# A change to a kernel

A Trainium2 kernel in raw Bass. Each change is traced through the code before it is run; then its result is given, and at the end why.

## The inputs

From the reference program:

~~~python
D_MODEL = 1024
BATCH = 1
SEQ = 512
DEPTH = 2
N_MIXERS = 2
Q_BLOCK = 128
NORM_EPS = 1e-6
FOX_HEADS = 16
FOX_HEAD_DIM = D_MODEL // FOX_HEADS
FOX_WIDTH = FOX_HEADS * FOX_HEAD_DIM
MLA_HEADS = 16
MLA_NOPE_DIM = 64
MLA_ROPE_DIM = 32
MLA_V_DIM = 64
MLA_Q_RANK = 384
MLA_KV_RANK = 256
ROPE_BASE = 10000.0
D_FF = 2816
CONV_WIDTH = 3
N_FOX_LAYERS = (DEPTH + 1) // 2
N_MLA_LAYERS = DEPTH // 2
kernel_name = 'hybrid_fox_mla_convffn_adaln'
_drawn_inputs = setup_inputs
def setup_inputs(seed: int = 0) -> dict:
    key = jax.random.key(seed)
    ks = jax.random.split(key, 20)
    D = D_MODEL
    nrm = jax.random.normal
    f32 = jnp.float32
    x = nrm(ks[0], (BATCH, SEQ, D), f32)
    c = nrm(ks[1], (BATCH, D), f32)
    ada_w = nrm(ks[2], (DEPTH, 2, D, 3 * D), f32) * D ** -0.5
    ada_b = 0.02 * nrm(ks[3], (DEPTH, 2, 3 * D), f32)
    fox_w_in = nrm(ks[4], (N_FOX_LAYERS, D, 3 * FOX_WIDTH + FOX_HEADS), f32) * D ** -0.5
    fox_w_in = fox_w_in.at[..., 3 * FOX_WIDTH:].multiply(0.1)
    fox_b_f = jnp.linspace(2.0, 6.0, FOX_HEADS, dtype=f32)[None, :] + 0.1 * nrm(ks[5], (N_FOX_LAYERS, FOX_HEADS), f32)
    fox_w_o = nrm(ks[6], (N_FOX_LAYERS, FOX_WIDTH, D), f32) * FOX_WIDTH ** -0.5
    mla_w_a = nrm(ks[7], (N_MLA_LAYERS, D, MLA_Q_RANK + MLA_KV_RANK + MLA_ROPE_DIM), f32) * D ** -0.5
    mla_g_q = 1.0 + 0.02 * nrm(ks[8], (N_MLA_LAYERS, MLA_Q_RANK), f32)
    mla_g_kv = 1.0 + 0.02 * nrm(ks[9], (N_MLA_LAYERS, MLA_KV_RANK), f32)
    mla_w_uq = nrm(ks[10], (N_MLA_LAYERS, MLA_Q_RANK, MLA_HEADS * (MLA_NOPE_DIM + MLA_ROPE_DIM)), f32) * MLA_Q_RANK ** -0.5
    mla_w_ukv = nrm(ks[11], (N_MLA_LAYERS, MLA_KV_RANK, MLA_HEADS * (MLA_NOPE_DIM + MLA_V_DIM)), f32) * MLA_KV_RANK ** -0.5
    mla_w_o = nrm(ks[12], (N_MLA_LAYERS, MLA_HEADS * MLA_V_DIM, D), f32) * (MLA_HEADS * MLA_V_DIM) ** -0.5
    ffn_w_in = nrm(ks[13], (DEPTH, D, 2 * D_FF), f32) * D ** -0.5
    ffn_conv_w = nrm(ks[14], (DEPTH, CONV_WIDTH, 2 * D_FF), f32) * CONV_WIDTH ** -0.5
    ffn_conv_b = 0.02 * nrm(ks[15], (DEPTH, 2 * D_FF), f32)
    ffn_w_out = nrm(ks[16], (DEPTH, D_FF, D), f32) * D_FF ** -0.5
    final_g = 1.0 + 0.02 * nrm(ks[17], (D,), f32)
    return {'x': x, 'c': c, 'ada_w': ada_w, 'ada_b': ada_b,
            'fox_w_in': fox_w_in, 'fox_b_f': fox_b_f, 'fox_w_o': fox_w_o,
            'mla_w_a': mla_w_a, 'mla_g_q': mla_g_q, 'mla_g_kv': mla_g_kv,
            'mla_w_uq': mla_w_uq, 'mla_w_ukv': mla_w_ukv, 'mla_w_o': mla_w_o,
            'ffn_w_in': ffn_w_in, 'ffn_conv_w': ffn_conv_w, 'ffn_conv_b': ffn_conv_b,
            'ffn_w_out': ffn_w_out, 'final_g': final_g}
def setup_inputs(seed=0):
    import zlib
    import numpy as np
    out = dict(_drawn_inputs(seed))
    spreads = {}
    factors = {'mla_g_q': 8.0, 'mla_g_kv': 8.0, 'ffn_conv_b': 3.645, 'final_g': 2.886}
    for name, (base, spread) in spreads.items():
        noise = np.random.default_rng([zlib.crc32(name.encode()), seed]).standard_normal(out[name].shape)
        drawn = base * np.exp(spread * noise) if base else spread * noise
        out[name] = jnp.asarray(drawn.astype(out[name].dtype))
    for name, factor in factors.items():
        out[name] = (out[name] * factor).astype(out[name].dtype)
    return out
~~~

## The kernel

This version passes the check below. Parts that the changes do not touch are left out, as marked.

~~~python
from contextlib import ExitStack
import numpy as np
import concourse.bass as bass
from concourse import mybir
F32 = mybir.dt.float32
F32R = mybir.dt.float32r
BF16 = mybir.dt.bfloat16
ALU = mybir.AluOpType
ACT = mybir.ActivationFunctionType
AX = mybir.AxisListType
P = 128
D = 1024
DT = D // P
S = 512
QB = S // P
HEADS = 16
HD = 64
PAIRS = HEADS // 2
ROPE = 32
MQ = HD + ROPE
QR, KVR = 384, 256
QRT, KVRT = QR // P, KVR // P
FF = 2816
# ... lines 24 to 26 left out
MODT = 3 * DT
# ... lines 28 to 31 left out
C_FOX = 0
C_FOXO = C_FOX + 3 * PAIRS
C_UP0 = C_FOXO + DT
C_DOWN0 = C_UP0 + 2 * FFT
C_MA = C_DOWN0 + 3 * DT
C_KR = C_MA + QRT + KVRT
C_V = C_KR + 1
C_MLA = C_V + 2
C_MLAO = C_MLA + 3 * PAIRS
# ... lines 41 to 48 left out
T_MA = T_DOWN0 + DT
T_KR = T_MA + QRT + KVRT
# ... lines 51 to 61 left out
N_CKV, N_CQ, N_FINAL = 3, 4, 6
# ... lines 63 to 68 left out
FIRST = ((D, 2 * P), (D + 2 * P, 2 * P), (D + 4 * P, 4 * P), (0, 4 * P), (4 * P, 4 * P))
# ... lines 70 to 74 left out
ADA_END = tuple(sum(DT // GK if is_gate else DT for is_gate, _ in ADA_GROUPS[:n + 1])
                for n in range(len(ADA_GROUPS)))
ADA_OUT = {4: ADA_END[1]}
# ... lines 78 to 82 left out
UP_SUM = {10: 2, 26: 3, 42: 4}
DOWN_SUM = {8: 5, 16: 6}
LAST_FILL = (0, 4, 8, 11, 14, 17, 19, 20, 21, 22, 24, 33)
# ... lines 86 to 92 stand in the diff
ADA_RAW = ADA_END[1] - 1
U0 = {1: 0, 2: DT, 5: 2 * DT}
U_MOD = {1: 1, 2: 2, 5: 3}
SUM_OPS = 4
# ... lines 97 to 99 left out
V_GF = V_B + SUBS * MODT
V_GQ = V_GF + DT
V_GKV = V_GQ + QRT
# ... lines 103 to 105 left out
def chunk_k(n):
    if C_MLA <= n < C_MLAO:
        return (QRT, QRT, KVRT)[(n - C_MLA) % 3]
# ... lines 109 to 112 left out
def slot_loads(n):
    if n == C_KR:
        return 3
# ... lines 116 to 123 stand in the diff
          mla_w_uq, mla_w_ukv, mla_w_o, ffn_w_in, ffn_conv_w, ffn_conv_b, ffn_w_out, final_g,
          rope, out):
    with ExitStack() as ctx:
        def sb(name, shape, dt):
            return ctx.enter_context(nc.sbuf_tensor(name, shape, dt))
        def sem(name):
            return ctx.enter_context(nc.semaphore(name))
        xT = sb("xT", [P, DT, S], F32)
        with nc.sbuf_tensor("first_scale", [P, 2 * DT * S], F32) as room:
            first_scale = room
        with nc.sbuf_tensor("below_mid", [P, 3 * DT * S], F32):
            with nc.sbuf_tensor("mid", [P, 14 * S], F32) as room:
                mid = room
        with nc.sbuf_tensor("below", [P, 2 * DT * S + FFT * S + DT * S], F32):
            with nc.sbuf_tensor("soft", [P, 14 * S], F32) as room:
                soft = room
        hh = sb("hh", [P, DT, S], F32R)
        hl = sb("hl", [P, DT, S], F32R)
        gh = sb("gh", [P, FFT * S], F32R)
        gl = sb("gl", [P, FFT * S], F32R)
        raw = sb("raw", [P, 2, DT, P], F32)
        wh = sb("wh", [P, 2, DT, P], F32R)
        wl = sb("wl", [P, 2, DT, P], F32R)
        tmp = sb("tmp", [P, 6, S], F32)
# ... lines 148 to 178 left out
        PJ = [bank(f"pj{i}") for i in range(2)]
        SC = [bank(f"sc{i}") for i in range(2)]
        TR = [bank(f"tr{i}") for i in range(2)]
        OV = [bank(f"ov{i}") for i in range(2)]
        def tile(g, t):
            return g[:, t * S:(t + 1) * S] if isinstance(t, int) else g[:, bass.ds(t * S, S)]
        def u_tile(n, m, high):
            if n == 2:
                g = hh if high else hl
                return g[:, m, :] if isinstance(m, int) else g[:, bass.ds(m, 1), :]
            return tile(gh if high else gl, m + DT)
        def first_u(kt, high):
# ... lines 191 to 199 stand in the diff
                return tile(gh if high else gl, kt)
            return (hh if high else hl)[:, kt, :]
        shift_w = diag[:, 0:2 * P].rearrange("p (s q) -> p s q", q=P)
# ... lines 203 to 212 left out
        def pt32(h, b):
            o, step = (b * P, S) if h == 0 else ((QB - b) * S, S + P)
# ... lines 215 to 223 left out
        def v_tile(k):
            c0 = (DT * (k // QB) + QRT + k % QB) * S
            return first_scale[:, c0:c0 + S]
        def v_head(t, h, kb):
            v, at = divmod((2 * t + h) * HD, S)
# ... lines 229 to 259 left out
        raw_in = [sem(f"raw_in{i}") for i in range(2)]
        first_in = [sem(f"first_in{i}") for i in range(2)]
        w_hi = sem("w_hi")
        w_lo = sem("w_lo")
        mm = sem("mm")
        ev_a = sem("ev_a")
        ev_d = sem("ev_d")
# ... lines 267 to 325 left out
        cn_pre = sem("cn_pre")
        cn_hi = sem("cn_hi")
        cn_lo = sem("cn_lo")
# ... lines 329 to 340 left out
        o_hi = sem("o_hi")
        o_lo = sem("o_lo")
        kr = sem("kr")
# ... lines 344 to 349 stand in the diff
        silu_s = sem("silu_s")
        gate_s = sem("gate_s")
        g_hi = sem("g_hi")
# ... lines 353 to 364 left out
        def first_w(b):
            n = FIRST[b][1]
            if b < FIRST_SCALES:
                at = DT * (FIRST[b][0] - D)
# ... lines 369 to 393 left out
        def _(sp):
            vec = stage[:, 0, :]
            for src, r0, n in ((c.rearrange("b (t q) -> (b t) q", q=P), V_C, DT),
# ... lines 397 to 400 left out
                sp.dma_start(vec[r0:r0 + n, :], src).then_inc(vec_in, 16)
            for t in range(QB):
                sp.dma_start(xs[t], x[0, t * P:(t + 1) * P, :]).then_inc(x_in[t], 16)
            def slot_free(n):
                if not isinstance(n, int) or n >= 2:
                    sp.wait_ge(w_hi, n - 1)
                    sp.wait_ge(w_lo, n - 1)
            def ada_load(p):
# ... lines 409 to 416 left out
                if not is_gate:
                    to, src = ada_w_sb[:, p % 2, :], w[g * P:(g + 1) * P, 0:2 * D]
                else:
                    k0 = g * GK * P
                    to = ada_tiles(p)
                    src = w[k0:k0 + GK * P, 2 * D:3 * D].rearrange("(t p) n -> p t n", p=P)
                sp.dma_start(to, src).then_inc(ada_in[p % 2], 16)
            def rows_out(n):
                is_gate, k = ADA_GROUPS[n]
                if is_gate:
# ... lines 427 to 429 left out
                    to, row, done = mod_in[:, 2 * DT:MODT], row_g, gate_cols
                else:
# ... lines 432 to 434 left out
                    to, row, done = mod_in[:, 0:2 * DT], row_w, ada_cols
# ... lines 436 to 440 left out
            def load(n0, kt, src, c0=0, c1=P):
                sp.dma_start(raw[:, n0 % 2, 0:kt, c0:c1], src.rearrange("(t p) n -> p t n", p=P)
                             ).then_inc(raw_in[n0 % 2], 16)
# ... lines 444 to 447 left out
            for b in range(BLOCKS):
                c0, n = FIRST[b]
# ... lines 450 to 480 left out
            for i in range((PAIRS - 2) // 2):
                for j in range(6):
                    n = C_FOX + 6 * i + 6 + j
                    c0 = (j % 3) * D + (2 * i + 2 + j // 3) * P
# ... lines 485 to 495 left out
            def mlp(l):
                def up(i, j):
                    slot_free(i * 2 + (C_UP[l] + j))
                    c0 = i * P + j * FF
# ... lines 500 to 541 left out
            for j in range(QRT + KVRT):
                c0 = QR + j * P if j < KVRT else (j - KVRT) * P
# ... lines 544 to 548 left out
            load(C_KR, DT, mla_w_a[0][:, r0:r0 + ROPE // 2], MQ + ROPE // 2, P)
            uq, ukv = mla_w_uq[0], mla_w_ukv[0]
            for v in range(2):
                slot_free(C_V + v)
                for kt in range(KVRT):
                    sp.dma_start(raw[:, (C_V + v) % 2, QB * kt:QB * kt + QB, :].rearrange("p a (b n) -> p (a b) n", n=HD),
                                 ukv[kt * P:(kt + 1) * P, v * D:(v + 1) * D].rearrange("p (h n) -> p h n", n=P)[:, :, HD:P]
                                 ).then_inc(raw_in[(C_V + v) % 2], 16)
            for t in range(PAIRS):
                n = C_MLA + 3 * t
                slot_free(n)
# ... lines 560 to 571 stand in the diff
                    load(n + 2, KVRT, ukv[:, c0:c0 + HD], h * HD, (h + 1) * HD)
            dense(C_MLAO, mla_w_o[0])
            mlp(1)
            for f in range(2):
                for t in range(QB):
                    sp.wait_ge(fin_e if t % 2 else fin_d, 2 * f + t // 2 + 1)
                    sp.dma_start(out[0, t * P:(t + 1) * P, f * S:(f + 1) * S], xs[t][:, f * S:(f + 1) * S]
                                 ).then_inc(out_s, 16)
            sp.wait_ge(out_s, 16 * 2 * QB)
        @block.gpsimd
        def _(pool):
# ... lines 583 to 598 left out
            for part, row0 in enumerate((0, 32, HD + 1, HD + 33)):
                pool.wait_ge(pc, 7 + part)
# ... lines 601 to 603 left out
            def shift_sum(n0, side, k):
                c0 = 2 * SUM_OPS * (k - 1) + side * SUM_OPS
                prod = tmp[:, 4:6, :].rearrange("p a (j q) -> p (a j) q", q=P)
                pool.wait_ge(raw_in[n0 % 2], landed(n0, 0, 0))
                if c0:
                    pool.wait_ge(c_acc, c0)
# ... lines 610 to 612 left out
                for step, half in enumerate((4, 2, 1)):
                    pool.wait_ge(c_acc, c0 + step + 1)
                    pool.tensor_tensor(prod[:, 0:half, :] if half > 1 else shift_w[:, side:side + 1, :],
                                       prod[:, 0:half, :], prod[:, half:2 * half, :], ALU.add).then_inc(c_acc, 1)
            def late_norm(k, C):
                pool.wait_ge(mod_ok, k)
                if k != 2:
                    pool.wait_ge(mm, (C_FOXO if k == 1 else C_MLAO) + 1)
# ... lines 621 to 623 left out
            late_norm(2, C_MA)
            late_norm(3, C_UP1)
        @block.scalar
        def _(act):
            def split(n0, i=0, per=0):
                kt = chunk_k(n0)
# ... lines 630 to 640 stand in the diff
                if n in (N_CKV, N_CQ):
                    sqrt_table(n)
                act.wait_ge(mean, n)
                act.activation(stat[:, 0, :], OV[0][:, 0:QB], ACT.Sqrt, bias=eps[:, 0:1]).then_inc(dev, 1)
            def high(k, kt):
                act.wait_ge(pre, DT * k + kt + 1)
                act.activation(h_tile(k, kt, True), hpre[kt % 2] if k else first_pre(kt), ACT.Identity, bias=mod[:, k, kt:kt + 1]).then_inc(h_hi, 1)
            def z_take(j, n, C, T):
                act.wait_ge(c_acc, C_SUM[n] + 2 * SUM_OPS)
                act.wait_ge(mm, C + j + 1)
                act.activation(z_tile(j), PJ[(T + j) % 2][:, :], ACT.Copy).then_inc(z_t, 1)
            def modulated_late(k, n, C, T):
# ... lines 653 to 662 left out
                act.activation(shift_c[:, :], SC[1][:, 0:2], ACT.Copy).then_inc(c_s, 1)
# ... lines 664 to 667 left out
            def block_take(b):
# ... lines 669 to 671 left out
                act.activation(row_w[:, 0:FIRST[b][1]], block_psum(b), ACT.Copy).then_inc(block_sb, 1)
# ... lines 673 to 675 left out
            def first_z(j):
                act.wait_ge(mm, j + 1)
# ... lines 678 to 680 left out
            act.activation(cols[:, :], TR[0][:, 0:V_ROWS], ACT.Copy).then_inc(cols_r, 1)
# ... lines 682 to 685 left out
            for t in range(QB):
# ... lines 687 to 691 left out
                act.activation(xT[:, 0:4, t * P:(t + 1) * P], SC[0][:, :], ACT.Copy).then_inc(x_e, 1)
# ... lines 693 to 760 left out
            def mod_rows(k):
# ... lines 762 to 764 left out
                act.activation(row_w, (OV[1] if k == 1 else SC[0])[:, :], ACT.Copy).then_inc(row_sb, 1)
            def gate_rows(k):
# ... lines 767 to 769 left out
                act.activation(row_g, (SC[1] if k else OV[1])[:, 0:GW], ACT.Copy).then_inc(gate_sb, 1)
# ... lines 771 to 786 left out
            def pair_take(t, done=0):
                act.wait_ge(pv, t * 2 + (2 * done + 2))
                act.activation(tile(gh, t), OV[0][:, :], ACT.Copy).then_inc(o_hi, 1)
# ... lines 790 to 810 left out
            def split_after(n0, i, per, nxt):
                act.wait_ge(mm, i * per + (n0 + 1))
                if nxt is None:
                    split(n0 + 2, i, per)
                else:
                    split(nxt + n0 + 2)
            last = PAIRS // 2 - 1
            for i in range(last):
                for w in range(8):
                    fox_step(i, w, True, None)
                    if (i, w) == (2, 2):
# ... lines 822 to 827 stand in the diff
                for j in range(n):
                    act.wait_ge(cn_pre, done + j + 1)
                    act.activation(ckv_tile(gh, j) if n == KVRT else hh[:, j, :],
                                   z_tile(j) if n == KVRT else tmp[:, j, :], ACT.Copy).then_inc(cn_hi, 1)
            def residual(m, tile0, norm_n, j):
                act.wait_ge(ev_d, tile0 + 1)
                act.wait_ge(ssq_s, m + SSQ_END[norm_n - 1])
                src = xT[:, m, :] if isinstance(m, int) else xT[:, bass.ds(m, 1), :]
                act.activation(sqb[j % 2], src, ACT.Square).then_inc(ev_a, 1)
                if norm_n in U0:
# ... lines 838 to 840 left out
                    s1 = mod[:, k, DT + m:DT + m + 1] if isinstance(m, int) else mod[:, k, bass.ds(m + DT, 1)]
                    act.activation(u_tile(norm_n, m, True), src, ACT.Identity, scale=s1).then_inc(u_hi, 1)
            def dense(C, T, norm_n):
                if norm_n == 5:
                    act.wait_ge(mod_ok, U_MOD[norm_n])
                def step(i, j, nxt):
# ... lines 847 to 862 stand in the diff
                C, T = C_UP[l], T_UP[l]
                def pair(i, par, nxt):
                    m = i * 2 + par
                    for side, y in ((0, tmp[:, par, :]), (1, tmp[:, 2 + par, :])):
                        j = 2 * par + side
                        split_after(C + j, i, 4, nxt)
# ... lines 869 to 871 left out
                    act.wait_ge(ev_d, i * 4 + (T + 2 * par + 1))
# ... lines 873 to 888 left out
                act.wait_ge(ev_d, T + 3)
# ... lines 890 to 909 left out
                def down(i, nxt):
                    for j in range(6):
# ... lines 912 to 915 left out
                        if nxt is not None and C + nxt + j + 2 >= C_END:
                            act.wait_ge(mm, C + nxt + j + 1)
# ... lines 918 to 936 left out
            for j in range(QRT + KVRT):
                if j >= KVRT:
                    act.wait_ge(mm, C_MA + j + 1)
                    split(C_MA + j + 2)
                else:
                    if j == 0:
                        act.wait_ge(h_lo, DT * 3)
                    act.wait_ge(ev_d, T_MA + j + 1)
# ... lines 945 to 947 left out
                act.activation(tmp[:, 3, :], z_tile(j) if j < KVRT else PJ[(T_MA + j) % 2][:, :], ACT.Square
                               ).then_inc(ev_a, 1)
                if j == KVRT + 1:
# ... lines 951 to 960 stand in the diff
                    act.wait_ge(mm, C_V + v + 1)
                else:
                    act.wait_ge(v_mm, (QB - 1) * v + q + 1)
                act.activation(v_tile(k), PJ[(T_MLA + k) % 2][:, :], ACT.Copy).then_inc(v_ev, 1)
            def take_nope(t):
                act.wait_ge(mm, C_MLA + 3 * t + 1)
                act.activation(mla_tile(gh, 0, t), PJ[(T_MLA + 3 * t) % 2][:, :], ACT.Copy, scale=MLA_SCALE
                               ).then_inc(ev_a, 1)
            def take_rope(t):
                act.wait_ge(ev_d, T_MLA + 3 * t + 2)
                act.activation(mla_tile(gh, 1, t), rotated(t), ACT.Copy).then_inc(ev_a, 1)
# ... lines 972 to 996 stand in the diff
                t, d = divmod(w, QB)
                for g in halves(w):
                    exp(g, U_MLA + g, d, mla_bank(g))
                if w:
                    for g in halves(w - 1):
                        turned(g % 2, g % 8 // 2, R_MLA + g, g % 2)
# ... lines 1003 to 1010 stand in the diff
                turned(g % 2, g % 8 // 2, R_MLA + g, g % 2)
            pair_take(PAIRS - 1, PAIRS)
            dense(C_MLAO, T_MLAO, 5)
            norm(5)
            modulated_late(3, 5, C_UP1, T_UP1)
            mlp(1, 6)
            norm(6)
# ... lines 1018 to 1024 left out
        def _(dve):
            def f32(ap):
                return ap.bitcast(F32)
            def split(n0, i=0, per=0):
                kt = chunk_k(n0)
                dve.wait_ge(w_hi, i * per + (n0 + 1))
                dve.tensor_tensor(wl[:, n0 % 2, 0:kt, :], (raw_tile(n0) if not per else raw[:, n0 % 2, :, :])[:, 0:kt, :],
                                  f32(wh[:, n0 % 2, 0:kt, :]), ALU.subtract).then_inc(w_lo, 1)
            def split_after(n0, i, per, nxt):
                if nxt is None:
# ... lines 1035 to 1040 stand in the diff
                                  cols[:, V_B + MODT * k:V_B + MODT * k + 2 * DT], ALU.add
                                  ).then_inc(mod_pre, 1)
                dve.wait_ge(mod_pre, k)
# ... lines 1044 to 1075 left out
            def ada_step(p):
                is_gate, k, g, _ = ADA[p]
                dve.wait_ge(ada_in[p % 2], 16 * (p // 2 + 1))
                if g:
                    dve.wait_ge(ada_acc, ada_count(p))
                for t in range(GK if is_gate else 1):
                    w, was = [ada_tiles(q)[:, t, :] if is_gate else ada_w_sb[:, q % 2, :] for q in (p, p - 1)]
                    c_col = csil[:, g * GK + t:g * GK + t + 1] if is_gate else csil[:, g:g + 1]
                    if g:
                        ins = dve.scalar_tensor_tensor(out=w, in0=w, scalar=c_col, in1=was, op0=ALU.mult, op1=ALU.add)
                    else:
                        ins = dve.tensor_scalar(w, w, c_col, None, ALU.mult)
                ins.then_inc(ada_acc, 1)
            def norm(n):
                dve.wait_ge(dev, n + 1)
                if n:
                    dve.wait_ge(rb, n)
                dve.reciprocal(stat[:, 1, :], stat[:, 0, :]).then_inc(rstd, 1)
# ... lines 1094 to 1099 left out
            def modulated(k, norm_n, late=None):
# ... lines 1101 to 1105 left out
                def low(kt):
# ... lines 1107 to 1208 left out
            dve.tensor_tensor_scan(fga[0], fga[4], fga[1], 0.0, ALU.add, ALU.subtract).then_inc(fg_d, 1)
# ... lines 1210 to 1214 left out
            dve.tensor_tensor(cum[32:32 + HEADS, :], fga[0], f32(cum[0:HEADS, :]), ALU.subtract).then_inc(fg_d, 1)
            for j, to, hi in ((0, q_tile(gl, 0), q_tile(gh, 0)), (1, k_tile(gl, 0), k_tile(gh, 0))):
                dve.wait_ge(ev_a, j + 1)
                dve.scalar_tensor_tensor(out=to, in0=z_tile(j), scalar=shift_c[:, j:j + 1], in1=f32(hi),
                                         op0=ALU.add, op1=ALU.subtract).then_inc(ev_d, 1)
# ... lines 1220 to 1233 left out
            def pair_take(t, done=0):
                dve.wait_ge(o_hi, t + (done + 1))
                dve.tensor_tensor(tile(gl, t), OV[0][:, :], f32(tile(gh, t)), ALU.subtract).then_inc(o_lo, 1)
            def fox_step(i, w, fill, nxt):
# ... lines 1238 to 1254 left out
                if fill and d == 1:
                    split_after(n0, i, 6, nxt)
                    fox_q(t0, 1 - j)
                if fill and d == 2:
                    split_after(n0 + 1, i, 6, nxt)
                    fox_k(t0 + 1, 1 - j)
            last = PAIRS // 2 - 1
            for i in range(last):
                for w in range(8):
                    fox_step(i, w, True, None)
# ... lines 1265 to 1270 stand in the diff
            def residual(m, j, tile_n, bk, k, norm_n):
                add(m, bk, k)
                square_add(m, j, tile_n, norm_n)
            def add(m, bk, k):
                g = mod[:, k, 2 * DT + m:2 * DT + m + 1] if isinstance(m, int) else \
                    mod[:, k, bass.ds(m + 2 * DT, 1)]
                dve.scalar_tensor_tensor(out=xtile(m), in0=PJ[bk][:, :], scalar=g, in1=xtile(m),
                                         op0=ALU.mult, op1=ALU.add).then_inc(ev_d, 1)
            def u_low(m, norm_n):
                k = U_MOD[norm_n]
                s1 = mod[:, k, DT + m:DT + m + 1] if isinstance(m, int) else mod[:, k, bass.ds(m + DT, 1)]
                dve.wait_ge(u_hi, m + (U0[norm_n] + 1))
# ... lines 1283 to 1289 left out
            def square_add(m, j, tile_n, norm_n):
                if isinstance(m, int) and m == DT - 1:
# ... lines 1292 to 1295 left out
            def dense(C, T, k, norm_n):
                def step(i, j, nxt, ahead=False):
                    late = ahead or (nxt is not None and j == 1)
                    if nxt is not None and j == 0 and norm_n in U0:
                        dve.wait_ge(c_acc, C_SUM[norm_n] + SUM_OPS)
                    if not late:
# ... lines 1302 to 1308 stand in the diff
                        shift_scale(1)
                        dve.wait_ge(mod_ok, 1)
                    if norm_n in U0:
                        u_low(i * 2 + j, norm_n)
# ... lines 1313 to 1329 stand in the diff
                C, T = C_UP[l], T_UP[l]
                def pair(i, par, nxt):
                    m = i * 2 + par
                    yg, yv = tmp[:, par, :], tmp[:, 2 + par, :]
                    for side, y in ((0, yg), (1, yv)):
# ... lines 1335 to 1337 left out
                        split_after(C + j, i, 4, nxt)
# ... lines 1339 to 1342 left out
                        dve.scalar_tensor_tensor(out=y[:, 2:S], in0=bk[:, 0:S - 2], scalar=ccol(l, 0, f),
                                                 in1=y[:, 2:S], op0=ALU.mult, op1=ALU.add).then_inc(ev_d, 1)
# ... lines 1345 to 1347 left out
                    dve.wait_ge(ev_d, i * 4 + (T + 2 * par + 2))
                    gated(m, yg, yv)
                def gated(m, yg, yv):
# ... lines 1351 to 1354 left out
                    dve.tensor_tensor(tile(gl, m), yv, f32(tile(gh, m)), ALU.subtract).then_inc(g_lo, 1)
                def taken(j, y, f, ops):
# ... lines 1357 to 1361 left out
                    dve.scalar_tensor_tensor(out=y[:, 2:S], in0=bk[:, 0:S - 2], scalar=ccol(l, 0, f),
                                             in1=y[:, 2:S], op0=ALU.mult, op1=ALU.add).then_inc(ev_d, ops)
# ... lines 1364 to 1381 left out
                dve.wait_ge(ev_d, T + 4)
# ... lines 1383 to 1399 left out
                def down(i, nxt):
                    for j in range(6):
# ... lines 1402 to 1417 left out
                        if l == 0:
                            c0 = (nxt or 6 * i) + j
# ... lines 1420 to 1446 left out
            def latents_pre(n, norm_n, gcol):
                dve.wait_ge(rb, norm_n + 1)
                for j in range(n):
                    dve.scalar_tensor_tensor(out=latent(n, j), in0=latent(n, j),
                                             scalar=cols[:, gcol + j:gcol + j + 1], in1=OV[1][:, :],
                                             op0=ALU.mult, op1=ALU.mult).then_inc(cn_pre, 1)
            def latents_lo(n, done):
                for j in range(n):
                    to, hi = (ckv_tile(gl, j), ckv_tile(gh, j)) if n == KVRT else (hl[:, j, :], hh[:, j, :])
                    dve.wait_ge(cn_hi, done + j + 1)
                    dve.tensor_tensor(to, latent(n, j), f32(hi), ALU.subtract).then_inc(cn_lo, 1)
            for j in range(QRT + KVRT):
# ... lines 1459 to 1462 left out
                if j >= KVRT:
                    dve.tensor_copy(tmp[:, j - KVRT, :], bk[:, :]).then_inc(ev_d, 1)
# ... lines 1465 to 1469 left out
                if j == KVRT:
                    norm(N_CKV)
                if j == KVRT + 2:
# ... lines 1473 to 1492 stand in the diff
                dve.tensor_tensor(mla_tile(gl, 3, 0)[part * ROPE:(part + 1) * ROPE, :], kt,
                                  f32(mla_tile(gh, 3, 0)[0:ROPE, :]), ALU.subtract).then_inc(kr_lo, 1)
            dve.wait_ge(kr_lo, 2)
            dve.tensor_copy(mla_tile(gl, 3, 0)[HD:P, :], f32(mla_tile(gl, 3, 0)[0:HD, :])).then_inc(kr_lo, 1)
            def take_nope(t):
                dve.wait_ge(ev_a, T_MLA + 3 * t + 1)
                dve.scalar_tensor_tensor(out=mla_tile(gl, 0, t), in0=PJ[(T_MLA + 3 * t) % 2][:, :], scalar=MLA_SCALE,
                                         in1=f32(mla_tile(gh, 0, t)), op0=ALU.mult, op1=ALU.subtract
                                         ).then_inc(ev_d, 1)
            def rotate(t):
                dve.wait_ge(mm, C_MLA + 3 * t + 2)
                dve.scalar_tensor_tensor(out=rotated(t), in0=PJ[(T_MLA + 3 * t + 1) % 2][:, :], scalar=MLA_SCALE,
                                         in1=rope_sb[:, :], op0=ALU.mult, op1=ALU.mult).then_inc(ev_d, 1)
            def rope_low(t):
                dve.wait_ge(ev_a, T_MLA + 3 * t + 2)
                dve.tensor_tensor(mla_tile(gl, 1, t), rotated(t), f32(mla_tile(gh, 1, t)), ALU.subtract
                                  ).then_inc(rot_lo, 1)
            def take_key(t):
# ... lines 1511 to 1517 stand in the diff
            rotate(0)
            split(C_MLA + 3)
            rope_low(0)
            take_key(0)
            split(C_MLA + 4)
            def mla_step(w):
# ... lines 1524 to 1528 left out
                if t and d == 1:
                    pair_take(t - 1, PAIRS)
                if t < PAIRS - 1 and d < 3:
                    if d == 1:
# ... lines 1533 to 1543 stand in the diff
            dve.wait_ge(gate_ok, 3)
            dense(C_MLAO, T_MLAO, 2, 5)
            norm(5)
            modulated(3, 5, C_UP1)
            mlp(1, 3, 6)
            norm(6)
            dve.wait_ge(rstd, N_FINAL + 1)
            for f in range(2):
                for t in (0, 2):
                    dve.wait_ge(fin_t, fin_done(f, t))
                    dve.tensor_scalar(xs[t][:, f * S:(f + 1) * S], fin_bank(f, t)[:, :], stat[:, 1, t:t + 1], None,
# ... lines 1555 to 1569 stand in the diff
                        ins.then_inc(mm, 1)
            def bank_free(tile_n):
                if not isinstance(tile_n, int) or tile_n >= 2:
                    pe.wait_ge(ev_a, tile_n - 1)
                    pe.wait_ge(ev_d, tile_n - 1)
            def h_h(kt):
                return hh[:, kt, :]
            def h_l(kt):
                return hl[:, kt, :]
            def norm(n, col):
                pe.wait_ge(ssq_s, SSQ_END[n])
                for b in range(QB):
                    ins = pe.matmul(OV[0][:, b:b + 1], ssq[:, b * P:(b + 1) * P], inv_n[:, col:col + 1],
                                    start=True, stop=True)
                ins.then_inc(mean, 1)
# ... lines 1585 to 1595 left out
            def norm_late(n, tile_n, C, T):
# ... lines 1597 to 1600 left out
                def part(j, a, e):
                    for kt in range(a, e):
                        pe.wait_ge(u_lo, U0[n] + kt + 1)
# ... lines 1604 to 1617 left out
            def spread(n):
                pe.wait_ge(rstd, n + 1)
                for b in range(QB):
                    ins = pe.matmul(OV[1][:, b * P:(b + 1) * P], stat[:, 1, b:b + 1].broadcast_to([P, P]),
                                    ident[:, :], start=True, stop=True)
                ins.then_inc(rb, 1)
            def ada_sum(n):
# ... lines 1625 to 1634 left out
                to = OV[1] if n < 2 else SC[1] if is_gate else SC[0]
# ... lines 1636 to 1810 left out
            def g_h(kt):
                return tile(gh, kt)
            def g_l(kt):
                return tile(gl, kt)
            def out_fill(C, T, done, each, lo, hi):
                for n in range(lo, min(hi, EARLY[C])):
                    j, at = divmod(n, 3 * (DT - 1))
                    if at == 0:
                        bank_free(T + j)
                    if at % 3 == 0:
                        pe.wait_ge(o_lo, done + each * (at // 3 + 1))
# ... lines 1822 to 1831 left out
            def fox_step(i, w, fill, early):
# ... lines 1833 to 1835 left out
                if w < 8:
                    if d == 0:
                        pe.wait_ge(ev_d, t0 - 1)
# ... lines 1839 to 1861 left out
                if w < 8 and d == 1:
                    pe.wait_ge(ev_d, t0)
# ... lines 1864 to 1868 left out
            last = PAIRS // 2 - 1
# ... lines 1870 to 1874 left out
            def dense(C, T, heads_done):
                pe.wait_ge(o_lo, heads_done)
                for j, a in enumerate((3 * (DT - 1), EARLY[C] - 3 * (DT - 1))):
# ... lines 1878 to 1891 stand in the diff
                if m % 4 == 3:
                    ins.then_inc(fin_t, 1)
            def fin_turn(m):
# ... lines 1895 to 1934 left out
            dense(C_FOXO, T_FOXO, PAIRS)
            norm_late(1, T_FOXO + DT - 1, C_UP0, T_UP0)
            mlp(0)
            norm_late(2, T_DOWN0 + DT - 1, C_MA, T_MA)
            def ma_h(kt):
                return h_tile(2, kt, True)
            def ma_l(kt):
                return h_tile(2, kt, False)
            for j in range(2, QRT + KVRT + 1):
                if j < 4:
# ... lines 1945 to 1952 stand in the diff
                if j == KVRT + 1:
# ... lines 1954 to 1964 stand in the diff
                return hl[:, kt, :]
            def ukv_h(kt):
                return ckv_tile(gh, kt)
            def ukv_l(kt):
                return ckv_tile(gl, kt)
            def v_products(v):
                s = (C_V + v) % 2
                for q in range(QB):
# ... lines 1973 to 1975 left out
                    elif k == 1:
                        pe.wait_ge(ev_d, T_KR + 1)
                    else:
                        pe.wait_ge(v_ev, k - 1)
                    if q == 0:
                        pe.wait_ge(w_hi, C_V + v + 1)
                        pe.wait_ge(w_lo, C_V + v + 1)
                    for kt in range(KVRT):
                        for term in range(3):
                            ins = pe.matmul(PJ[(T_MLA + k) % 2][:, :], ckv_tile(gl if term == 1 else gh, kt)[:, q * P:(q + 1) * P],
# ... lines 1986 to 1991 stand in the diff
                if t >= PAIRS:
                    return
                for w, (a, e, rh, rl) in enumerate(((0, 9, uq_h, uq_l), (9, 18, uq_h, uq_l), (18, 24, ukv_h, ukv_l))):
                    at, end = max(lo, a), min(hi, e)
                    if at >= end:
                        continue
                    if at == a:
                        bank_free(T_MLA + 3 * t + w)
                    product(C_MLA + 3 * t + w, 0, 0, at - a, end - a, rh, rl, PJ[(T_MLA + 3 * t + w) % 2])
            def mla_scores(w):
# ... lines 2002 to 2005 left out
                if d == 0:
                    pe.wait_ge(ev_d, T_MLA + 3 * t + 3)
# ... lines 2008 to 2042 left out
            pe.wait_ge(cn_lo, KVRT)
            for v in range(2):
                v_products(v)
            pe.wait_ge(cn_lo, KVRT + QRT)
# ... lines 2047 to 2098 left out
~~~

## The check

Each version is built for the chip and then run in the instruction-level simulator with its race detector on. The run must end, and the outputs must be finite and agree with the reference within bounds. A version can fail by a data race, a semaphore race, a deadlock, NaN or inf, wrong values, a read of memory that it has not written, or a refusal by the build. The simulator fills memory that was never written with NaN and refuses most reads of bytes that still belong to an earlier tile.

## Change 1, to the kernel above

~~~diff
--- before.py
+++ after.py
@@ -86,7 +86,7 @@
 MLA_AHEAD = 6
 MLA_FILL = (0, 6, 11, 18, 24, 30)
 MLA_TILES = ((13, 14), (15, 16), (17, 20), (21, 21))
-MLA_LAST = (0, 3, 6, 8, 9, 11, 12, 14, 15, 17, 18, 29, 35, 42)
+MLA_LAST = (0, 3, 6, 8, 9, 11, 12, 14, 15, 17, 18, 27, 34, 42)
 FOX_ADA_AT = ((1, 2), (3, 4), (6, 6), (8, 9), (11, 11), (13, 14), (16, 16), (18, 19), (21, 22), (24, 24), (26, 27))
 FOX_ADA_LOAD = {(0, 2): 2, (0, 4): 3, (1, 0): 4, (1, 1): 5, (1, 4): 6, (1, 5): 7, (2, 2): 8, (2, 4): 9, (2, 5): 10}
 FOXO_ADA_LOAD = {2: 11, 4: 12}
@@ -116,8 +116,10 @@
     if C_V <= n < C_MLA:
         return KVRT
     if C_MLA <= n < C_MLAO:
-        return (2, 6, 2)[(n - C_MLA) % 3]
+        return (2, 0, 2)[(n - C_MLA) % 3]
     return 1
+def rope_pair(n):
+    return (n - C_MLA) // 3 if C_MLA <= n < C_MLAO and (n - C_MLA) % 3 == 1 else None
 def slot_count(n):
     return 16 * sum(slot_loads(c) for c in range(n % 2 + 2, n + 1, 2))
 def build(nc, x, c, ada_w, ada_b, fox_w_in, fox_b_f, fox_w_o, mla_w_a, mla_g_q, mla_g_kv,
@@ -191,9 +193,16 @@
             return tile(gh if high else gl, kt)
         def first_pre(kt):
             return (mid if kt < 4 else soft)[:, (8 + kt % 4) * S:(9 + kt % 4) * S]
+        def rope_raw(t):
+            c0 = t % 2 * QRT * P
+            return mid[:, c0:c0 + QRT * P].rearrange("p (t q) -> p t q", q=P)
+        def out_ahead(g):
+            return g[:, 0:2, :].rearrange("p a (b q) -> p (a b) q", q=P)
         def raw_tile(n):
             if isinstance(n, int) and n < 2:
                 return (mid, soft)[n][:, 12 * S:14 * S].rearrange("p (t q) -> p t q", q=P)
+            if isinstance(n, int) and rope_pair(n) is not None:
+                return rope_raw(rope_pair(n))
             return raw[:, n % 2, :, :]
         def h_tile(k, kt, high):
             if k == 2:
@@ -344,6 +353,7 @@
         kr_hi = sem("kr_hi")
         kr_lo = sem("kr_lo")
         rot_lo = sem("rot_lo")
+        rope_w_in = [sem(f"rope_w_in{i}") for i in range(2)]
         v_mm = sem("v_mm")
         v_ev = sem("v_ev")
         tap = sem("tap")
@@ -560,12 +570,17 @@
                 for h in range(2):
                     c0 = (2 * t + h) * MQ
                     load(n, QRT, uq[:, c0:c0 + HD], h * HD, (h + 1) * HD)
-                slot_free(n + 1)
+                if t < 2:
+                    sp.wait_ge(mm, C_MA)
+                else:
+                    sp.wait_ge(w_hi, n - 4)
+                    sp.wait_ge(w_lo, n - 4)
                 for h in range(2):
                     c0, to = (2 * t + h) * MQ + HD, h * HD
-                    load(n + 1, QRT, uq[:, c0:c0 + ROPE], to, to + ROPE)
-                    load(n + 1, QRT, uq[:, c0 + ROPE // 2:c0 + ROPE], to + ROPE, to + ROPE + ROPE // 2)
-                    load(n + 1, QRT, uq[:, c0:c0 + ROPE // 2], to + ROPE + ROPE // 2, to + HD)
+                    for a, e, at in ((0, ROPE, 0), (ROPE // 2, ROPE, ROPE), (0, ROPE // 2, ROPE + ROPE // 2)):
+                        sp.dma_start(rope_raw(t)[:, :, to + at:to + at + e - a],
+                                     uq[:, c0 + a:c0 + e].rearrange("(t p) n -> p t n", p=P)
+                                     ).then_inc(rope_w_in[t % 2], 16)
                 slot_free(n + 2)
                 for h in range(2):
                     c0 = (2 * t + h) * P
@@ -630,11 +645,17 @@
                 n = i * per + n0
                 if not per and n0 < 2:
                     act.wait_ge(first_in[n0], 16)
+                elif not per and rope_pair(n0) is not None:
+                    act.wait_ge(rope_w_in[rope_pair(n0) % 2], 96 * (rope_pair(n0) // 2 + 1))
                 else:
                     act.wait_ge(raw_in[n0 % 2], landed(n0, i, per))
                 if per or n0 >= 2:
                     act.wait_ge(mm, n - 1)
                 act.activation(wh[:, n0 % 2, 0:kt, :], (raw_tile(n0) if not per else raw[:, n0 % 2, :, :])[:, 0:kt, :], ACT.Copy).then_inc(w_hi, 1)
+            def split_ahead(C):
+                act.wait_ge(raw_in[C % 2], slot_count(C + 2))
+                act.wait_ge(mm, C)
+                act.activation(out_ahead(hh), raw[:, C % 2, :, :], ACT.Copy).then_inc(w_hi, 1)
             def sqrt_table(n):
                 act.activation(early[:, n:n + 1], eps[:, 0:1], ACT.Sqrt)
             def norm(n):
@@ -822,6 +843,8 @@
                         gate_rows(0)
             for w in range(9):
                 fox_step(last, w, w < 4, 6 * last)
+                if w == 5:
+                    split_ahead(C_FOXO)
                 if w == 7:
                     rows_take(1)
             def latents_hi(n, done):
@@ -847,16 +870,12 @@
                     if nxt is not None and j == 1:
                         sqrt_table(norm_n)
                         residual(i * 2 + j, i * 2 + (T + j), norm_n, j)
-                    split_after(C + j, i, 2, nxt)
+                    if i or j:
+                        split_after(C + j, i, 2, nxt)
                     if nxt is None or j == 0:
                         residual(i * 2 + j, i * 2 + (T + j), norm_n, j)
-                if C == C_FOXO:
-                    for n in range(DT - 2):
-                        step(n // 2, n % 2, None)
-                else:
-                    with act.Fori(0, DT // 2 - 1) as i:
-                        for j in range(2):
-                            step(i, j, None)
+                for n in range(DT - 2):
+                    step(n // 2, n % 2, None)
                 for j in range(2):
                     step(DT // 2 - 1, j, DT - 2)
             def mlp(l, norm_n):
@@ -951,10 +970,9 @@
                     norm(N_CKV)
                 if j == KVRT + 2:
                     latents_hi(KVRT, 0)
+            split(C_KR + 2)
             norm(N_CQ)
             act.activation(early[:, 7:8], eps[:, 0:1], ACT.Exp).then_inc(ev_a, 1)
-            latents_hi(QRT, KVRT)
-            split(C_KR + 2)
             def take_v(k):
                 v, q = divmod(k, QB)
                 if q == QB - 1:
@@ -972,25 +990,30 @@
             def take_key(t):
                 act.wait_ge(mm, C_MLA + 3 * t + 3)
                 act.activation(mla_tile(gh, 2, t), PJ[(T_MLA + 3 * t + 2) % 2][:, :], ACT.Copy).then_inc(ev_a, 1)
-            for k in range(2):
-                take_v(k)
-            act.wait_ge(kr, 2)
-            for part in range(2):
+            def key_high(part):
+                act.wait_ge(kr, 2)
                 act.activation(mla_tile(gh, 3, 0)[part * ROPE:(part + 1) * ROPE, :], tmp[0:ROPE, 3, :], ACT.Copy
                                ).then_inc(kr_hi, 1)
-            for k in range(2, QB):
-                take_v(k)
+            take_v(0)
+            take_v(1)
+            latents_hi(QRT, KVRT)
+            take_v(2)
+            take_v(3)
             split(C_MLA)
+            take_v(4)
+            key_high(0)
+            take_v(5)
+            key_high(1)
+            take_v(6)
             act.wait_ge(kr_hi, 2)
             act.activation(mla_tile(gh, 3, 0)[HD:P, :], mla_tile(gh, 3, 0)[0:HD, :].bitcast(F32), ACT.Copy
                            ).then_inc(kr_hi, 1)
-            for k in range(QB, 2 * QB):
-                take_v(k)
+            take_v(7)
             split(C_MLA + 1)
             take_nope(0)
             split(C_MLA + 2)
+            split(C_MLA + 3)
             take_rope(0)
-            split(C_MLA + 3)
             take_key(0)
             split(C_MLA + 4)
             def mla_step(w):
@@ -1003,8 +1026,13 @@
                 if t and d == 1:
                     pair_take(t - 1, PAIRS)
                 if t < PAIRS - 1 and d < 3:
-                    split(C_MLA + 3 * t + 5 + d)
+                    if (t, d) != (PAIRS - 2, 2):
+                        split(C_MLA + 3 * t + 5 + d)
                     (take_nope, take_rope, take_key)[d](t + 1)
+                if (t, d) == (PAIRS - 1, 0):
+                    split(C_MLAO + 1)
+                if (t, d) == (PAIRS - 1, 1):
+                    split_ahead(C_MLAO)
             for w in range(QB * PAIRS):
                 mla_step(w)
             for g in halves(QB * PAIRS - 1):
@@ -1035,6 +1063,9 @@
                     split(n0 + 2, i, per)
                 elif nxt + n0 + 2 < C_END:
                     split(nxt + n0 + 2)
+            def split_ahead(C):
+                dve.wait_ge(w_hi, C + 3)
+                dve.tensor_tensor(out_ahead(hl), raw[:, C % 2, :, :], f32(out_ahead(hh)), ALU.subtract).then_inc(w_lo, 1)
             def shift_scale(k):
                 dve.wait_ge(ada_cols, 16 * k)
                 dve.tensor_tensor(mod[:, k, 0:2 * DT], mod_in[:, 0:2 * DT],
@@ -1265,6 +1296,8 @@
                     fox_ada(8 * i + w)
             for w in range(9):
                 fox_step(last, w, w < 4, 6 * last)
+                if w == 5:
+                    split_ahead(C_FOXO)
                 fox_ada(8 * last + w)
             def xtile(m):
                 return xT[:, m, :] if isinstance(m, int) else xT[:, bass.ds(m, 1), :]
@@ -1302,7 +1335,7 @@
                         split_after(C + j, i, 2, nxt)
                     dve.wait_ge(mm, i * 2 + (C + j + 1))
                     add(i * 2 + j, (T + j) % 2, k)
-                    if late and (nxt is None or norm_n not in U0):
+                    if late and nxt is not None and norm_n not in U0:
                         split_after(C + j, i, 2, nxt)
                     square_add(i * 2 + j, j, i * 2 + (T + j), norm_n)
                     if norm_n == 1 and first(i) and j == 0:
@@ -1313,17 +1346,10 @@
                 dve.memset(ssq[:, :], 0.0).then_inc(ssq_s, 1)
                 if norm_n == 5:
                     dve.wait_ge(mod_ok, U_MOD[norm_n])
-                if C == C_FOXO:
-                    for n in range(DT - 2):
-                        step(n // 2, n % 2, None, n == 0)
-                        if n in ADA_OUT:
-                            ada_step(ADA_OUT[n])
-                else:
-                    for j in range(2):
-                        step(0, j, None, j == 0)
-                    with dve.Fori(1, DT // 2 - 1) as i:
-                        for j in range(2):
-                            step(i, j, None)
+                for n in range(DT - 2):
+                    step(n // 2, n % 2, None, n == 0)
+                    if C == C_FOXO and n in ADA_OUT:
+                        ada_step(ADA_OUT[n])
                 for j in range(2):
                     step(DT // 2 - 1, j, DT - 2)
             def mlp(l, k, norm_n):
@@ -1473,20 +1499,21 @@
                     dve.wait_ge(ev_d, T_MA + KVRT)
                     latents_pre(KVRT, N_CKV, V_GKV)
                     latents_lo(KVRT, 0)
-            norm(N_CQ)
             kt, twin = tmp[0:ROPE, 3, :], tmp[0:ROPE, 4, :]
             bk = PJ[T_KR % 2]
-            dve.wait_ge(ev_d, T_KR)
-            latents_pre(QRT, N_CQ, V_GQ)
             dve.wait_ge(mm, C_KR + 1)
             dve.wait_ge(ssq_s, SSQ_END[N_CQ])
             dve.tensor_tensor(kt, bk[HD:MQ, :], rope_sb[HD:MQ, :], ALU.mult).then_inc(kr, 1)
+            dve.wait_ge(cn_lo, KVRT)
             dve.tensor_tensor(twin, bk[MQ:P, :], rope_sb[MQ:P, :], ALU.mult).then_inc(ev_d, 1)
-            latents_lo(QRT, KVRT)
+            norm(N_CQ)
             split(C_KR + 2)
             dve.wait_ge(kr, 1)
             dve.wait_ge(ev_d, T_KR + 1)
             dve.tensor_tensor(kt, kt, twin, ALU.add).then_inc(kr, 1)
+            latents_pre(QRT, N_CQ, V_GQ)
+            latents_lo(QRT, KVRT)
+            split(C_MLA)
             dve.wait_ge(kr, 2)
             for part in range(2):
                 dve.wait_ge(kr_hi, part + 1)
@@ -1511,7 +1538,6 @@
                 dve.wait_ge(ev_a, T_MLA + 3 * t + 3)
                 dve.tensor_tensor(mla_tile(gl, 2, t), PJ[(T_MLA + 3 * t + 2) % 2][:, :], f32(mla_tile(gh, 2, t)),
                                   ALU.subtract).then_inc(ev_d, 1)
-            split(C_MLA)
             split(C_MLA + 1)
             take_nope(0)
             split(C_MLA + 2)
@@ -1533,11 +1559,16 @@
                         rotate(t + 1)
                     if d == 2:
                         rope_low(t + 1)
-                    split(C_MLA + 3 * t + 5 + d)
+                    if (t, d) != (PAIRS - 2, 2):
+                        split(C_MLA + 3 * t + 5 + d)
                     if d == 0:
                         take_nope(t + 1)
                     if d == 2:
                         take_key(t + 1)
+                if (t, d) == (PAIRS - 1, 0):
+                    split(C_MLAO + 1)
+                if (t, d) == (PAIRS - 1, 1):
+                    split_ahead(C_MLAO)
             for w in range(QB * PAIRS):
                 mla_step(w)
             pair_take(PAIRS - 1, PAIRS)
@@ -1555,15 +1586,16 @@
                                       ALU.mult).then_inc(fin_d, 1)
         @block.tensor
         def _(pe):
-            def product(n0, i, per, j0, j1, rh, rl, bank_, start=True, stop=True):
+            def product(n0, i, per, j0, j1, rh, rl, bank_, start=True, stop=True, ahead=False):
                 s = n0 % 2
+                high, low = (out_ahead(hh), out_ahead(hl)) if ahead else (wh[:, s, :, :], wl[:, s, :, :])
                 kts = chunk_k(n0)
                 if j0 == 0:
                     pe.wait_ge(w_hi, i * per + (n0 + 1))
                     pe.wait_ge(w_lo, i * per + (n0 + 1))
                 for j in range(j0, min(j1, 3 * kts)):
                     kt, term = divmod(j, 3)
-                    ins = pe.matmul(bank_[:, :], (wl if term == 2 else wh)[:, s, kt, :],
+                    ins = pe.matmul(bank_[:, :], (low if term == 2 else high)[:, kt, :],
                                     (rl if term == 1 else rh)(kt),
                                     start=start and j == 0, stop=stop and j == 3 * kts - 1)
                     if j == 3 * kts - 1:
@@ -1878,14 +1910,9 @@
                     product(C + j, 0, 0, a, 3 * DT, g_h, g_l, PJ[(T + j) % 2])
                 def step(i, j):
                     pe.wait_ge(ev_d, i * 2 + (T + j - 1))
-                    product(C + j, i, 2, 0, 3 * DT, g_h, g_l, PJ[(T + j) % 2])
-                if C == C_FOXO:
-                    for n in range(2, DT):
-                        step(n // 2, n % 2)
-                else:
-                    with pe.Fori(1, DT // 2) as i:
-                        for j in range(2):
-                            step(i, j)
+                    product(C + j, i, 2, 0, 3 * DT, g_h, g_l, PJ[(T + j) % 2], ahead=(i, j) == (1, 0))
+                for n in range(2, DT):
+                    step(n // 2, n % 2)
             def turn_out(m, t):
                 ins = pe.transpose(fin_bank(m // 4, t)[:, m % 4 * P:(m % 4 + 1) * P],
                                    (last_x if m == DT - 1 else xT[:, m, :])[:, t * P:(t + 1) * P], ident[:, :])
@@ -1945,8 +1972,7 @@
                     pe.wait_ge(z_t, j + 3)
                 else:
                     bank_free(T_MA + j)
-                half = 12 if C_MA + j == C_KR else 3 * DT
-                for kt in range(half // 3):
+                for kt in range(DT):
                     if j == 2:
                         pe.wait_ge(h_lo, DT * 2 + kt + 1)
                     product(C_MA + j, 0, 0, 3 * kt, 3 * kt + 3, ma_h, ma_l, PJ[(T_MA + j) % 2])
@@ -1954,11 +1980,7 @@
                     norm(N_CKV, 2)
                 if j == KVRT + 2:
                     spread(N_CKV)
-            pe.wait_ge(cn_pre, KVRT)
             norm(N_CQ, 1)
-            product(C_KR, 0, 0, 12, 15, ma_h, ma_l, PJ[T_KR % 2])
-            spread(N_CQ)
-            product(C_KR, 0, 0, 15, 3 * DT, ma_h, ma_l, PJ[T_KR % 2])
             def uq_h(kt):
                 return hh[:, kt, :]
             def uq_l(kt):
@@ -1986,6 +2008,9 @@
                                             (wl if term == 2 else wh)[:, s, QB * kt:QB * kt + QB, :].rearrange("p a n -> p (a n)"),
                                             start=kt == 0 and term == 0, stop=kt == KVRT - 1 and term == 2)
                     ins.then_inc(mm if q == QB - 1 else v_mm, 1)
+                    if k == 1:
+                        pe.wait_ge(cn_pre, KVRT)
+                        spread(N_CQ)
             def mla_product(t, lo, hi):
                 if lo >= 24:
                     t, lo, hi = t + 1, lo - 24, hi - 24
~~~

### Trace

1. Hunks, in order.
 - `MLA_LAST`: 29, 35 become 27, 34.
 - `slot_loads`: rope chunks take 0 loads. `rope_pair` is new.
 - `rope_raw` (768 columns of `mid`), `out_ahead` (tiles 0 and 1 of `hh`/`hl`), and a new branch of `raw_tile`.
 - `rope_w_in[2]`; SP's rope loads move to it.
 - ACT: `split` gains a rope wait; `split_ahead` is added; `dense` is unrolled; the latent/V/key order changes; the MLA tail splits move.
 - DVE: the same counterparts.
 - PE: `product(ahead)`, `dense` unrolled, KR product unsplit, `spread(N_CQ)` moved into `v_products`.

2. Numbers: C_FOXO=24, C_UP0=32, C_DOWN0=76, C_MA=100, C_KR=105, C_V=106, C_MLA=108, C_MLAO=132. Rope chunks are 109, 112, ..., 130.

3. Do the rope load counts match? Each pair issues 2 heads × 3 pieces = 6 DMAs, 96 per pair, on `rope_w_in[t % 2]`. ACT waits `96 * (t // 2 + 1)`: 96 for t=0 and 1, 192 for t=2, 384 for t=7. Completion increments are only safe as a full count, and reuse for t+2 waits `w_hi >= n - 4`. For t=2, n=114 gives 110, meaning chunk 109 is split high; the `w_lo` wait covers the DVE's read of the same raw bytes. No two pairs share a semaphore in flight. The six pieces fill columns 0:32, 32:48, 48:64 of each 64-column half, so all 128 columns over 3 K tiles are written before the read.

4. Do the other raw slots still count? Chunks 108 and 110 put 2 loads each on slot 0, 112 none, 114 two. Load 114 waits `w_hi >= 113`, after chunk 110 was consumed. `slot_count` sums `slot_loads`, now 0 for the rope chunks, so the totals agree.

5. Where does `rope_raw` lie? `mid` begins 3·DT·S words past the end of `xT`, so 8 tiles into `gh`; the 768 columns are `gh` tile 8 and half of tile 9. `pair_take` uses tiles 0..7, and the `k == 2` branch of `h_tile` ends in `tile(gh if high else gl, kt)`, also 0..7. Loads for t<2 wait `mm >= 100`, when the last FFN product has read `gh`. `ckv_tile`, `mla_tile` and `rotated` are defined in omitted lines, so overlap there cannot be excluded or asserted.

6. `split_ahead(24)`, at w=5 of the last fox group. Chunks 24 and 25 are split by `split_after` with nxt=18 (n0+20 → 24, 25) before w=5; the third split is therefore chunk 26, raising `w_hi` to 27 = C+3, which DVE awaits. `slot_count(26)` matches slot 0. Is `hh` still an operand? `mm >= 24` says fox products 0..23 are finished; DVE writes `hl` behind ACT's increment. Could SP withhold chunk 26? It needs `w_hi >= 25`, met earlier; ADA load 10 ahead of it can depend only on earlier ADA steps, which FOX_ADA_AT puts at or before index 27, while w=5 is index 29. No cycle shows.

7. Fox/MLA output dense. ACT skips the split at (0,0); step (0,1) splits C+3, step (1,0) C+4, and so on. DVE at n=0 has `ahead=True`, so `late` is true, and the new `nxt is not None` stops its split too: the engines agree. At n=6 and 7 with nxt=6, both treat the step as before. PE at (1,0) waits `w_hi`/`w_lo` for 2+C+1 = C+3 and takes `out_ahead`; that view is 2×512 = 8×128 columns, kt 0..7. Chunk C+4 overwrites `wh` slot 0 after `mm >= C + 3`, so C is long finished. The unrolled loops replace runtime indices by the same integers: 0..5 then 6, 7.

8. MLA tail. Pair 6, d=1 splits chunk 108+18+6=132; d=2 would be 133, skipped on both engines; w=28 splits 133, w=29 splits 134. Chunk 133 waits `mm >= 132`, which `take_key(7)` already required. `split_ahead(132)` overwrites cq tiles 0 and 1 after all uq products. V lies at tiles 3..6 of `hh` and `hl` (`QRT + k % QB`), untouched. Can PE's fill want 133 too early? Entries at most 18 are unchanged; fill items 18..20 need `o_lo` 15, from `pair_take(6)` at w=29; items 21 and above follow these, and 133 is split at w=28 on ACT and DVE. The new limits 27 and 34 issue less early, and 42 still ends it.

9. KR and normalisation. PE drops `cn_pre` before `norm(N_CQ)`. What did it guard? OV[1], read by `latents_pre(KVRT)`; the moved `pe.wait_ge(cn_pre, KVRT)` stands directly before the new `spread(N_CQ)`. OV[0] is rewritten only after `spread(N_CKV)` waited `rstd`, which follows ACT's read. `stat[:,0]` is rewritten after `mean`, which PE posts after that same wait; `stat[:,1]` after `rb`.

10. DVE lost `wait_ge(ev_d, T_KR)` before `latents_pre(QRT)`. The later `wait_ge(ev_d, T_KR + 1)` precedes it now and is stronger, covering the tmp copies. `twin` writes tmp 4 earlier than before; could the kv latents still be read there? The new `dve.wait_ge(cn_lo, KVRT)` ends both DVE's latent reads and, through `cn_hi`, ACT's. `kt` writes tmp 3 after `ssq_s`.

11. Deadlock walk. ACT `split(107)` needs mm 106 (KR) and load 107, which needs `w_lo` 106, from splits in the loop. ACT `norm` needs PE's mean; DVE `norm` then gives rstd 5. PE: k=0, then k=1 needs `ev_d` T_KR+1 from `twin`, then spread gives rb 5. DVE `latents_pre(QRT)` runs; ACT took V 0 and 1, which need only those products, then `latents_hi`; DVE lows; V 2 and 3; chunk 108. Nothing loops back.

12. Does a V write meet live data? `take_v(0)` writes `hh` tile 3 after product k=0, issued after every MA product; the Trainium skill says of TensorE that matmuls complete in program order. `key_high` waits `kr` 2 in both calls, and DVE splits chunk 108 before it needs `kr_hi`; ACT splits 108 before `key_high(0)`, so that order closes.

13. ACT `split(111)` before `take_rope(0)` needs mm 110, chunk 109. That product's bank depends on older tiles, not on rope 0. DVE `rotate(0)` precedes its own `split(111)`. Load 111 needs `w_lo` 110, chunk 109 on DVE, already issued. Clean.

14. Weighing: counts, bank guards and order agree on every printed path. The riskiest new access is `rope_raw` in `gh` tiles 8 and 9: `sp.wait_ge(mm, C_MA)` closes its earlier FFN readers, and `w_hi`/`w_lo >= n - 4` its reuse, with placement against the MLA tiles unseen. The forecast is a pass.

Verdict before the run: it passes the check (chance of passing: 81 in 100).

### Result

The version passed the check. It also gave the right result on a Trainium2 chip.

## Why change 1 passed

A near version failed with a data race:

~~~text
RaceCondition: Single-core race (core 0)
WRITE(tmp) without proper synchronization with prior op READ(tmp) which is DVE instruction #710, but this WRITE is only synchronized with DVE instructions through #709.
Prior Instruction I-4276 : DVE TensorTensor wait:S[cn_hi]>=1 out=[dt.float32r@gl_set+9216:[[11264, 128], [1, 512]]] in=[dt.float32@tmp_set+2048:[[3072, 128], [1, 512]], dt.float32@gh_set+9216:[[11264, 128], [1, 512]]] op=AluOpType.subtract  update:S[cn_lo]++1
[cut]
~~~

From that version to this one:

~~~diff
--- before.py
+++ after.py
@@ -1505,4 +1505,5 @@
             dve.wait_ge(ssq_s, SSQ_END[N_CQ])
             dve.tensor_tensor(kt, bk[HD:MQ, :], rope_sb[HD:MQ, :], ALU.mult).then_inc(kr, 1)
+            dve.wait_ge(cn_lo, KVRT)
             dve.tensor_tensor(twin, bk[MQ:P, :], rope_sb[MQ:P, :], ALU.mult).then_inc(ev_d, 1)
             norm(N_CQ)
~~~

The easiest place to break was the early `twin` write. In the kernel before the change, DVE wrote it after `mm >= C_KR + 1`, and PE finished that product only after `spread(N_CQ)`. That waits for the reciprocal which DVE issues after `latents_lo(KVRT, 0)`. The change makes the KR product one piece and moves `spread(N_CQ)` behind V product 1, so `mm` no longer carries that link. The `rb` wait in `latents_pre(QRT, N_CQ, V_GQ)`, which carried it too, now stands after the write.

The added `dve.wait_ge(cn_lo, KVRT)` replaces it: both low-part subtractions must have completed before `twin` overwrites tile 4 of `tmp`.

The near version lacks only this line. Its message names the prior read: a subtract waiting `cn_hi>=1` and updating `cn_lo`, reading `tmp_set+2048`. The row is 3072 elements, six tiles of 512, so the offset is tile 4. That fits the first kv latent. The later write is not named; it is likely `twin`, the write that the line guards.

The rule comes from the message: a DVE write over bytes that an earlier DVE instruction reads needs a wait covering that instruction, or an explicit drain. The Vector page measures same-engine read-after-write, not this write-after-read, so harm from the near version on a chip is not run.

The trace in hindsight. The forecast was right. Step 10 decided it: it asked whether the kv latents could still be read when `twin` writes tmp 4, and closed that with `cn_lo`, the wait that the near version lacks. Step 9 named what the moved `cn_pre` wait guards, but not the `mm` link lost with the split KR product. Step 5 left the overlap of `rope_raw` with the MLA tiles open because `mla_tile`, `ckv_tile` and `rotated` are not printed; the pass settles that for this run. Step 6 rested partly on unprinted ADA load placement, and step 8 on unprinted use of `MLA_LAST`; the run shows no deadlock from either.

To carry over. When a change moves PE work that a DVE write was ordered behind, trace which earlier DVE reads of the same tile that semaphore chain covered, and check that a wait covering those reads, or an explicit drain, stands before the moved write.
